# A change to a kernel

A Trainium2 kernel in Tile. Each change is traced through the code before it is run; then its result is given, and at the end why.

## The inputs

From the reference program:

~~~python
D_MODEL = 1024
BATCH = 1
SEQ = 512
DEPTH = 2
GRID_W = 64
CTX_LEN = 256
HEAD_DIM = 64
N_Q_HEADS = 8
N_KV_HEADS = 2
ATTN_WIDTH = N_Q_HEADS * HEAD_DIM
KV_WIDTH = 2 * N_KV_HEADS * HEAD_DIM
CONV_CH = D_MODEL - ATTN_WIDTH
CONF_K = 31
ROPE_AXIS_DIM = HEAD_DIM // 2
ROPE_THETA = 10000.0
Q_BLOCK = 128
EVEN_IN = ATTN_WIDTH + KV_WIDTH + 2 * CONV_CH
SC_K = 3
N_EXPERTS = 16
EC_CAPACITY = 2
EXPERT_FF = 1024
N_MOD = 6
EPS = 1e-6
N_EVEN = (DEPTH + 1) // 2
N_ODD = DEPTH // 2
kernel_name = "hybrid_attn_conformer_shortconv_ec_moe_dit"
_drawn_inputs = setup_inputs
def setup_inputs(seed: int = 0) -> dict:
    key = jax.random.key(seed)
    ks = iter(jax.random.split(key, 32))
    def nrm(shape, s):
        return jax.random.normal(next(ks), shape, jnp.float32) * s
    def gain(shape):
        return 1.0 + nrm(shape, 0.1)
    L, D, E, F = DEPTH, D_MODEL, N_EXPERTS, EXPERT_FF
    return {
        "x": nrm((BATCH, SEQ, D), 1.0),
        "c": nrm((BATCH, D), 1.0),
        "ctx": nrm((BATCH, CTX_LEN, D), 1.0),
        "c_ctx": nrm((D,), 1.0),
        "ada_w": nrm((L, D, N_MOD * D), 0.5 * D ** -0.5),
        "ada_b": nrm((L, N_MOD * D), 0.1),
        "norm1_g": gain((L, D)),
        "norm2_g": gain((L, D)),
        "ev_w_in": nrm((N_EVEN, D, EVEN_IN), D ** -0.5),
        "ev_q_g": gain((N_EVEN, HEAD_DIM)),
        "ev_k_g": gain((N_EVEN, HEAD_DIM)),
        "ev_conv_w": nrm((N_EVEN, CONF_K, CONV_CH), CONF_K ** -0.5),
        "ev_conv_b": nrm((N_EVEN, CONV_CH), 0.02),
        "ev_ln_g": gain((N_EVEN, CONV_CH)),
        "ev_ln_b": nrm((N_EVEN, CONV_CH), 0.02),
        "ev_w_out": nrm((N_EVEN, ATTN_WIDTH + CONV_CH, D), (ATTN_WIDTH + CONV_CH) ** -0.5),
        "sc_w_in": nrm((N_ODD, D, 3 * D), D ** -0.5),
        "sc_conv_w": nrm((N_ODD, SC_K, D), SC_K ** -0.5),
        "sc_w_out": nrm((N_ODD, D, D), D ** -0.5),
        "moe_w_r": nrm((L, D, E), D ** -0.5),
        "moe_w_gate": nrm((L, E, D, F), D ** -0.5),
        "moe_w_up": nrm((L, E, D, F), D ** -0.5),
        "moe_w_down": nrm((L, E, F, D), F ** -0.5),
        "final_g": gain((D,)),
    }
def setup_inputs(seed=0):
    import zlib
    import numpy as np
    out = dict(_drawn_inputs(seed))
    spreads = {}
    factors = {'ctx': 5.438,
     'ev_q_g': 8.0,
     'ev_k_g': 8.0,
     'ev_conv_b': 8.0,
     'ev_ln_g': 2.944,
     'ev_ln_b': 8.0}
    for name, (base, spread) in spreads.items():
        noise = np.random.default_rng([zlib.crc32(name.encode()), seed]).standard_normal(out[name].shape)
        drawn = base * np.exp(spread * noise) if base else spread * noise
        out[name] = jnp.asarray(drawn.astype(out[name].dtype))
    for name, factor in factors.items():
        out[name] = (out[name] * factor).astype(out[name].dtype)
    return out
~~~

## The kernel

This version passes the check below. Parts that the changes do not touch are left out, as marked.

~~~python
from contextlib import ExitStack
import concourse.bass as bass
import concourse.tile as tile
from concourse import mybir
from concourse.masks import make_identity
from concourse._compat import with_exitstack
F32 = mybir.dt.float32
BF16 = mybir.dt.bfloat16
F32R = mybir.dt.float32r
I32 = mybir.dt.int32
U32 = mybir.dt.uint32
AF = mybir.ActivationFunctionType
OP = mybir.AluOpType
AX = mybir.AxisListType
D = 1024
S = 512
KD = D // 128
NT = S // 128
NCTX = 2
NE = 16
# ... lines 21 to 23 left out
SCHED = {"order": (
    "sp1 fl0 sp2 Lkv cx fl1 fl2 sp3 u1 cf0 cf1 cf2 Lq0 rt tp0.0 tp0.1 tp0.2 tp0.3 tp0.4 tp0.5 fl3 sp4 u2 "
    "u3 fl4 cf3 cf4 cf5 tp0.6 sp5 tp0.7 tp0.8 Lu1 tp0.9 tp0.10 tp0.11 tp0.12 tp0.13 tp0.14 sp6 fl5 cf7 "
    "cf6 u4 Lg1 tp0.15 tp1.0 sp7 u5 ks kp kr0 tp1.1 tp1.2 tp1.3 tp1.4 fl6 sp8 u6 Lq1 tp1.5 tp1.6 tp1.7 "
# ... lines 28 to 40 left out
    "st17 ex17 mn3 mr3 pv16 ad16 ln5 st18 ex18 g2 pv17 ad17 st19 ex19 rs lw0 lw1 pv18 ws0 st20 ln6 ws1 "
# ... lines 42 to 45 left out
def backbone(ctx, tc, x, c, cx, c_ctx, ada_w, ada_b, norm1_g, norm2_g, ev_w_in, ev_q_g, ev_k_g,
# ... lines 47 to 51 left out
    keep = ctx.enter_context(tc.tile_pool(name="keep", bufs=1))
    ringp = ctx.enter_context(tc.tile_pool(name="ringp", bufs=5))
    bigp = ctx.enter_context(tc.tile_pool(name="bigp", bufs=9))
    wp = ctx.enter_context(tc.tile_pool(name="wp", bufs=3))
    tp = ctx.enter_context(tc.tile_pool(name="tp", bufs=11))
    pp = ctx.enter_context(tc.tile_pool(name="pp", bufs=5))
    sp = ctx.enter_context(tc.tile_pool(name="sp", bufs=4))
    psum = ctx.enter_context(tc.tile_pool(name="psum", bufs=1, space=bass.MemoryType.PSUM))
    dramp = ctx.enter_context(tc.tile_pool(name="dramp", bufs=1, space=bass.MemoryType.DRAM))
# ... lines 61 to 64 left out
    def T(shape, dt=F32):
        return tp.tile(shape, dt, tag="t", name=nm("t"))
    def BIG(shape, dt=F32):
        return bigp.tile(shape, dt, tag="big", name=nm("big"))
    def W(shape, dt=F32):
        return wp.tile(shape, dt, tag="w", name=nm("w"))
    def P3(shape, dt=F32):
        return pp.tile(shape, dt, tag="p", name=nm("p"))
    def C4(shape, dt=F32):
        return tp.tile(shape, dt, tag="t", name=nm("t"))
    def RING(shape):
        return ringp.tile(shape, F32, tag="ring", name=nm("ring"))
    slots = [0]
    def SLOT(shape):
# ... lines 79 to 81 left out
        return BIG(shape) if i == 18 or j >= 8 else RING(shape) if j < 5 else W(shape)
    def PA(shape):
        return psum.tile(shape, F32, tag="pa", name=nm("pa"), bufs=2)
    def PB(shape):
        return psum.tile(shape, F32, tag="pb", name=nm("pb"), bufs=4)
    def SM(shape, dt=F32, tag="sm", bufs=14):
        return sp.tile(shape, dt, tag=tag, name=nm("sm"), bufs=bufs)
    def K(shape, name, dt=F32):
        return keep.tile(shape, dt, tag=name, name=name)
    def bcast_rows(src, n):
        return bass.AP(tensor=src.tensor, offset=src.offset, ap=[[0, 128], [1, n]])
    early = RING([128, 2048])
    used = [0]
    def EARLY(*dims):
        n = 1
        for d in dims:
            n *= d
        a = early[:, used[0]:used[0] + n]
        used[0] += n
        if len(dims) == 1:
            return a
        names = "abc"[:len(dims)]
        return a.rearrange(f"p ({' '.join(names)}) -> p {' '.join(names)}", **dict(zip(names, dims)))
    hall = K([128, NT, D], "hall")
# ... lines 106 to 118 stand in the diff
    act.dma_start(vb[12:36], sc_conv_w.rearrange("l k (j p) -> (l k j) p", p=128))
    vc = T([128, 128])
    act.dma_start(vc[0:124], ev_conv_w.rearrange("l k (j p) -> (l k j) p", p=128))
    qkg = EARLY(128)
    pool.dma_start(qkg[:, 0:64], bcast_rows(ev_q_g, 64))
    pool.dma_start(qkg[:, 64:128], bcast_rows(ev_k_g, 64))
    cst = EARLY(2, NT, 32)
    pool.dma_start(cst[:, 0], rope_cos.rearrange("(t p) f -> p t f", p=128))
    pool.dma_start(cst[:, 1], rope_sin.rearrange("(t p) f -> p t f", p=128))
    wr = K([128, 2, KD, NE], "wr")
    for l in range(2):
# ... lines 130 to 137 stand in the diff
    dve.memset(sel, 0.0)
    for j in range(4):
        dve.memset(sel[32 * j:32 * j + 1, 0:1], 1.0)
    G5 = K([128, D], "G5")
    iota = K([128, 128], "iota")
    pool.iota(iota, pattern=[[1, 128]], base=0, channel_multiplier=0, allow_small_or_imprecise_dtypes=True)
    rid = K([128, NT, 2], "rid")
    pool.iota(rid[:, :, 1], pattern=[[128, NT]], base=0, channel_multiplier=1, allow_small_or_imprecise_dtypes=True)
    pidx = K([128, 1], "pidx")
    pool.iota(pidx, pattern=[[0, 1]], base=0, channel_multiplier=1, allow_small_or_imprecise_dtypes=True)
    tri = K([128, 128], "tri", BF16)
    dve.tensor_scalar(tri, iota, pidx, None, op0=OP.is_ge)
    ones16 = K([128, 128], "ones16", BF16)
    dve.memset(ones16, 1.0)
    def vec_T(src, n, dst):
        p = PB([128, 128])
# ... lines 154 to 168 stand in the diff
        act.copy(st, ps.rearrange("p (a b) -> p a b", b=128))
        pt = PB([128, 4, 4, 32])
        for cb in range(4):
            pe.transpose(pt[:, cb], st[:, cb, :], ident)
        for b in range(2 if l == 0 and r == 0 else 1):
            dve.tensor_tensor(
                mT[l][b][:, r * 16:(r + 1) * 16].rearrange("p (g a) -> p a g", a=4),
                pt[:, :, :, b],
                vaT[:, l * 48 + r * 16:l * 48 + (r + 1) * 16].rearrange("p (g a) -> p a g", a=4),
                op=OP.add)
    def ada_chunk(l, r, k):
        w = RING([128, 2048])
        nc.sync.dma_start(w, ada_w[l, k * 128:(k + 1) * 128, r * 2048:(r + 1) * 2048])
        return w
    def ada_vec_steps(l, rounds):
        for r in rounds:
            acc = [C4([128, 512]) for _ in range(4)]
            for k in range(KD):
                w = ada_chunk(l, r, k)
                for g in range(4):
                    wg = w[:, g * 512:(g + 1) * 512]
                    if k == 0:
                        dve.tensor_scalar(acc[g], wg, cs0[:, k:k + 1], None, op0=OP.mult)
                    else:
                        dve.scalar_tensor_tensor(acc[g], wg, cs0[:, k:k + 1], acc[g], op0=OP.mult, op1=OP.add)
                yield
            yield
            ps = PB([128, 512])
            for g in range(4):
                pe.matmul(ps[32 * g:32 * g + 32, :], ones[:, 0:32], acc[g], start=True, stop=True,
                          tile_position=(0, 32 * g))
            ada_finish(l, r, ps)
    def ada_steps(jobs, ahead):
        ws = {}
        ps = None
        for i, (l, r, k) in enumerate(jobs):
# ... lines 205 to 208 left out
            if k == 0:
                ps = PB([128, 512])
            for g in range(4):
                pe.matmul(ps[32 * g:32 * g + 32, :], csil[:, k, :], w[:, g * 512:(g + 1) * 512],
                          start=(k == 0), stop=(k == KD - 1), tile_position=(0, 32 * g))
            if k == KD - 1:
                ada_finish(l, r, ps)
            yield
    def mod_scale(l, b, g0, s0, name):
        a = K([128, KD], name)
        dve.scalar_tensor_tensor(a, mT[l][b][:, s0 * 8:s0 * 8 + 8], 1.0, vaT[:, g0:g0 + 8],
                                 op0=OP.add, op1=OP.mult)
        return a
    def diag4(col):
        dg = T([128, 4, 128])
        dve.tensor_tensor(dg, ident[:, None, :].to_broadcast([128, 4, 128]),
                          col[:, :, None].to_broadcast([128, 4, 128]), op=OP.mult)
        return dg
    def diag_rows(dg):
        p = PB([128, 512])
        pe.matmul(p, ones, dg.rearrange("p a b -> p (a b)"), start=True, stop=True)
# ... lines 230 to 233 left out
    def gate_steps(l, G2):
        dg = [diag4(mT[l][0][:, 16 + half * 4:20 + half * 4]) for half in range(2)]
        yield
        for half in range(2):
            G2.append(C4([128, 512]))
            act.copy(G2[half], diag_rows(dg[half]))
        yield
    def by_pairs(a):
        q = min(128, a.shape[1] // 2)
        return a.rearrange("p (g q b) -> p g b q", b=2, q=q)
    def router_steps(l, got):
        a2 = mod_scale(l, 0, 112 + l * 8, 4, f"a2_{l}")
        sh2 = mT[l][0][:, 24:32]
        for k in range(KD):
            pool.tensor_scalar(wra[:, k, 0:NE], wr[:, l, k], a2[:, k:k + 1], None, op0=OP.mult)
        wb = T([128, KD, NE])
        dve.tensor_tensor(wb, wr[:, l], sh2[:, :, None].to_broadcast([128, KD, NE]), op=OP.mult)
        ws = SM([128, NE])
        dve.tensor_reduce(ws, wb.rearrange("p k e -> p e k"), axis=AX.X, op=OP.add)
        yield
        pc = PB([128, NE])
        pe.matmul(pc, ones, ws, start=True, stop=True)
        cb = SM([128, NE])
        dve.tensor_copy(cb, pc)
        pq = PB([128, 2, 2, KD // 2])
        for i, v in enumerate((a2, sh2)):
            for kb in range(2):
                for half in range(2):
                    pe.matmul(pq[64 * half:64 * half + 64, i, kb], by_pairs(ident)[:, 0, kb, :],
                              v.rearrange("p (g b) -> p b g", b=2)[:, half], start=True, stop=True,
                              tile_position=(0, 64 * half))
        av = K([128, 2, KD // 2, 2], "av")
# ... lines 266 to 289 stand in the diff
        ss = SM([128, len(tiles)])
        for i, a in enumerate(tiles):
            junk = PA([128, D])
            act.activation(junk, a, AF.Square, accum_out=ss[:, i:i + 1])
        return ss
    def rstd_steps(ss, n, got):
        yield from newton_steps(SM([128, n], tag=f"nt{n}", bufs=4), ss, 1.0 / D, n, got)
    def halves_rstd_steps(ss, tiles, got):
        n = len(tiles)
        s2 = SM([128, n])
        ts_ = slice(tiles[0], tiles[0] + n)
        dve.tensor_tensor(s2, ss[:, 0, ts_], ss[:, 1, ts_], op=OP.add)
        yield from rstd_steps(s2, n, got)
    def diag_of(rstd, dg):
        n = rstd.shape[1]
        dve.tensor_tensor(dg[:, 0:n], ident[:, None, :].to_broadcast([128, n, 128]),
# ... lines 306 to 312 stand in the diff
        pool.tensor_tensor(lo, src, hi.bitcast(F32), op=OP.subtract)
    def flip(xr, dg, n, k, p, t0=0):
# ... lines 315 to 327 stand in the diff
            for k in range(KD - lag, KD):
                hook(k)
    def mm3(o, terms, first=True, last=True):
        n = len(terms)
        for i, (ah, al, bh, bl) in enumerate(terms):
            pe.matmul(o, ah, bh, start=first and i == 0, stop=False)
            pe.matmul(o, ah, bl, start=False, stop=False)
            pe.matmul(o, al, bh, start=False, stop=last and i == n - 1)
    def load_piece(src, c0, slot=None):
        w = (slot or RING)([128, KD, 256])
        nc.sync.dma_start(w, src[:, c0:c0 + 256].rearrange("(k p) n -> p k n", p=128))
        return w
    def split_cols(w, j):
        hl = W([128, 2, KD, 128], F32R)
# ... lines 342 to 347 left out
    def run_units(units, ahead=2, done=None):
# ... lines 349 to 352 left out
        for i, (_, run) in enumerate(units):
            if i + ahead < len(units):
                done[i + ahead] = units[i + ahead][0]()
            run(done.pop(i))
    def chan_mm(p, w, Hh, Hl, mid=None):
        for kh in range(2):
            mm3(p, [(w[0][:, k], w[1][:, k], Hh[k], Hl[k]) for k in range(kh * 4, kh * 4 + 4)],
                first=(kh == 0), last=(kh == 1))
            if kh == 0 and mid:
                mid()
    def tok_mm(p, w, kh, Zh, Zl, n, first, last):
        for k in range(4):
            for t in range(n):
                ts_ = slice(t * 128, (t + 1) * 128)
# ... lines 367 to 375 stand in the diff
    def fill(n):
        for _ in range(n):
            next(adas, None)
# ... lines 379 to 385 stand in the diff
    hch = [hc[:, t] for t in range(NCTX)]
    hnh = [BIG([128, 4, S], F32R) for _ in range(2)]
    hnl = [BIG([128, 4, S], F32R) for _ in range(2)]
    Hh = [hnh[k // 4][:, k % 4] for k in range(KD)]
    Hl = [hnl[k // 4][:, k % 4] for k in range(KD)]
    raws = {"u0": pu0, "g0": pg0}
    first = {}
    def first_mm(p, w):
        def f(k):
            mm3(p, [(w[0][:, k], w[1][:, k], Hh[k], Hl[k])], first=(k == 0), last=(k == KD - 1))
# ... lines 396 to 402 stand in the diff
    MID = TAPS // 2
    rest = [k for k in range(TAPS) if k not in (MID, MID - 1)]
    def tap(j, i):
        gp = gpads[j]
        if i == 0:
            pair[j] = [T([128, S]), T([128, S])]
            accs[j] = pair[j][0]
            dve.tensor_scalar(pair[j][0], gp, vcT[:, MID * 4 + j:MID * 4 + j + 1], vbT[:, j:j + 1], op0=OP.mult,
                              op1=OP.add)
            dve.memset(pair[j][1][:, 0:1], 0.0)
            dve.tensor_scalar(pair[j][1][:, 1:S], gp[:, 0:S - 1], vcT[:, MID * 4 - 4 + j:MID * 4 - 3 + j], None,
                              op0=OP.mult)
        elif i < TAPS - 1:
# ... lines 416 to 418 left out
            dve.scalar_tensor_tensor(acc, gp[:, a + k - MID:b + k - MID], vcT[:, k * 4 + j:k * 4 + j + 1], acc,
# ... lines 420 to 431 left out
    qt = BIG([128, NT, 512])
    kvt = BIG([128, NT + NCTX, 256])
    ck = {}
    def load(name, c0):
        raws[name] = load_piece(win, c0)
    for i, (n_, c0) in enumerate((("kv", 512), ("q0", 0), ("u1", 1024), ("g1", 1536), ("q1", 256))):
        E(f"L{n_}", [], lambda n_=n_, c0=c0: load(n_, c0))
    def glu_units(j):
        def run_u(w):
            if j == 0:
                ck["u"] = first_p
                return
            ck["u"] = PB([128, S])
            chan_mm(ck["u"], w, Hh, Hl)
        def run_g(w):
            psg = PB([128, S])
# ... lines 448 to 454 stand in the diff
    def ctx_prep():
        ck["d"] = rstd_diag(hch, BIG([128, NCTX, 128]))
# ... lines 457 to 463 stand in the diff
    def kv_unit(kh):
        def run(w):
            if kh == 0:
                ck["p"] = PA([128, NT, 256])
                ck["c"] = PA([128, NCTX, 256])
            tok_mm(ck["p"], w, kh, Hh, Hl, NT, kh == 0, kh == 1)
            tok_mm(ck["c"], w, kh, [ck["h"][:, k] for k in range(KD)], [ck["l"][:, k] for k in range(KD)], NCTX,
                   kh == 0, kh == 1)
            if kh == 1:
                act.copy(kvt[:, 0:NT], ck["p"])
                act.copy(kvt[:, NT:NT + NCTX], ck["c"])
        return (lambda: split_rows(raws["kv"], kh), run)
    def q_unit(i, kh):
        def run(w):
            if kh == 0:
                ck["p"] = PA([128, NT, 256])
            tok_mm(ck["p"], w, kh, Hh, Hl, NT, kh == 0, kh == 1)
            if kh == 1:
                act.copy(qt[:, :, i * 256:(i + 1) * 256], ck["p"])
        return (lambda: split_rows(raws[f"q{i}"], kh), run)
    rs = {}
    def head_rstd(tag, srcs, nhead):
        n = len(srcs) * nhead
        ss = SM([128, n], tag=f"ss{tag}", bufs=1)
        for t, a in enumerate(srcs):
            sq = T([128, nhead, 64])
            act.activation(sq, a.rearrange("p (a b) -> p a b", b=64), AF.Square)
# ... lines 491 to 497 stand in the diff
        head_rstd(f"q{half}", [qt[:, t, half * 256:(half + 1) * 256] for t in range(NT)], 4)
    tabs = []
    def rope_tables():
        for i in range(2):
            tb = G5[:, i * 512:(i + 1) * 512].rearrange("p (a b c) -> p a b c", a=4, b=NT)
            g1 = qkg[:, i * 64:i * 64 + 32]
            g2 = qkg[:, i * 64 + 32:i * 64 + 64]
            for n_, (cs, g) in enumerate(((0, g1), (1, g2), (0, g2), (1, g1))):
                pool.tensor_tensor(tb[:, n_], cst[:, cs], g[:, None, :].to_broadcast([128, NT, 32]), op=OP.mult)
            tabs.append(tb)
    def rope(x1, x2, tb, u, d1, d2):
        pool.tensor_tensor(u[0], x1, tb[0], op=OP.mult)
# ... lines 510 to 512 left out
        pool.tensor_tensor(d1, u[0], u[1], op=OP.subtract)
        pool.tensor_tensor(d2, u[2], u[3], op=OP.add)
    kab = [BIG([128, 2048], F32R) for _ in range(2)]
    KA, KB = [b[:, 0:1536].rearrange("p (a b) -> p a b", a=2) for b in kab]
    KZ = [kab[1][:, 1536:2048], kab[0][:, 1536:1792]]
    def next_head():
        for z, ks_ in zip(KZ, (slice(0, S), slice(S, NK * 128))):
            dve.tensor_copy(z[0:64], KB[0:64, 1, ks_].bitcast(F32))
    dve.tensor_copy(KB[64:128], ones[64:128, 0:1][:, :, None].to_broadcast([64, 2, (NT + NCTX) * 128]))
    QT = [BIG([128, 4, S], F32R) for _ in range(2)]
    NK = NT + NCTX
    kk = {}
    def k_prep():
        kn = kk["n"] = P3([128, NK, 2, 64])
        dve.tensor_tensor(kn, kvt[:, :, 0:128].rearrange("p t (a b) -> p t a b", b=64),
                          rs["k"].rearrange("p (t a) -> p t a", a=2)[:, :, :, None].to_broadcast([128, NK, 2, 64]),
                          op=OP.mult)
        kr = kk["r"] = P3([128, NK, 2, 64])
        dve.tensor_tensor(kr[:, NT:].rearrange("p t a b -> p (t a) b"), kn[:, NT:].rearrange("p t a b -> p (t a) b"),
                          qkg[:, 64:128][:, None, :].to_broadcast([128, 2 * NCTX, 64]), op=OP.mult)
    def no_rows():
        for z in KZ:
            dve.tensor_scalar(z[64:128], ones[64:128, 0:1].to_broadcast([64, z.shape[1]]), 0.0, None, op0=OP.mult)
    def k_rope(a):
        kn, kr = kk["n"], kk["r"]
        u = T([128, 4, NT, 32])
        rope(kn[:, 0:NT, a, 0:32], kn[:, 0:NT, a, 32:64], [tabs[1][:, i] for i in range(4)],
             [u[:, i] for i in range(4)], kr[:, 0:NT, a, 0:32], kr[:, 0:NT, a, 32:64])
    def k_halves(t):
        k2 = kk[t] = T([128, 2, 3, 64], F32R)
        src = kk["r"][:, t]
        act.copy(k2[:, :, 0:2], src[:, :, None, :].to_broadcast([128, 2, 2, 64]))
        dve.tensor_tensor(k2[:, :, 2], src, k2[:, :, 0].bitcast(F32), op=OP.subtract)
    def k_flip(t):
        k2 = kk[t]
        p = PB([128, 2, 2, 128])
        for kv in range(2):
            pe.transpose(p[:, kv, 0], k2[:, kv, 0:2].bitcast(F32).rearrange("p a b -> p (a b)"), ident)
            pe.transpose(p[0:64, kv, 1], k2[:, kv, 2].bitcast(F32), ident)
# ... lines 552 to 555 left out
    E("ks", ["u5"], k_stats)
    E("kn", [], no_rows)
    E("kp", ["ks"], k_prep)
# ... lines 559 to 564 left out
    def q_prep(half, t):
        hs = slice(half * 4, half * 4 + 4)
# ... lines 567 to 569 left out
        dve.tensor_tensor(qn, qt[:, t].rearrange("p (a b) -> p a b", b=64)[:, hs],
                          rs[f"q{half}"][:, t * 4:t * 4 + 4][:, :, None].to_broadcast([128, 4, 64]), op=OP.mult)
        u = T([128, 4, 4, 32])
        rope(qn[:, :, 0:32], qn[:, :, 32:64], [tabs[0][:, i, t][:, None, :].to_broadcast([128, 4, 32]) for i in range(4)],
             [u[:, i] for i in range(4)], qr[:, :, 0:32], qr[:, :, 32:64])
    def q_halves(half, t):
        q2 = T([128, 4, 2, 64], F32R)
        act.copy(q2[:, :, 0], qq[half, t])
        dve.tensor_tensor(q2[:, :, 1], qq[half, t], q2[:, :, 0].bitcast(F32), op=OP.subtract)
        qq[half, t] = q2
    def q_flip(half, t):
        q2 = qq[half, t]
        p = PB([128, 4, 128])
        for i in range(4):
            pe.transpose(p[:, i], q2[:, i].bitcast(F32).rearrange("p a b -> p (a b)"), ident)
        act.copy(QT[half][:, :, t * 128:(t + 1) * 128], p)
    for half in range(2):
        E(f"qs{half}", [f"u{(7, 11)[half]}"], lambda half=half: q_stats(half))
        for t in range(NT):
            E(f"qp{half}{t}", [f"qs{half}", "rt"], lambda half=half, t=t: q_prep(half, t))
# ... lines 590 to 593 left out
    src = ("u0", "g0", "u0", "g0", "kv", "kv", "q0", "q0", "u1", "g1", "q1", "q1", "u1", "g1")
    ws = dict(first)
    def split_unit(i):
        ws[i] = units[i][0]()
    for i in range(1, 14):
        E(f"sp{i}", [f"sp{i - 1}"] * (i > 1) + ([f"L{src[i]}"] if src[i] not in ("u0", "g0") else []),
          lambda i=i: split_unit(i))
        E(f"u{i}", [f"sp{i}"] + [f"u{i - 1}"] * (i > 1) + [f"cf{k}" for k in range(KD)] * (i == 4),
          lambda i=i: units[i][1](ws.pop(i)))
    units[0][1](ws.pop(0))
    def ln_steps():
        def fold(srcs):
            p = PB([128, S])
            for j in range(4):
                pe.matmul(p[32 * j:32 * j + 32], ones[:, 0:32], srcs[j], start=True, stop=True,
                          tile_position=(0, 32 * j))
            sm_ = T([128, S])
# ... lines 611 to 613 left out
        pm = PB([128, S])
        pe.matmul(pm, sel[:, 0:1].to_broadcast([128, 128]), part, start=True, stop=True)
        mean = T([128, S])
# ... lines 617 to 622 left out
        sqs = [T([128, S]) for _ in range(4)]
        for j in range(4):
            act.activation(sqs[j], accs[j], AF.Square)
# ... lines 626 to 628 left out
        pv = PB([128, NT])
        for t in range(NT):
            pe.matmul(pv[:, t:t + 1], part[:, t * 128:(t + 1) * 128], sel[:, 0:1], start=True, stop=True)
        rstd = newton(SM([128, NT], tag="nt4", bufs=4), pv, 1.0 / S, NT)
        yield
        py = diag_rows(diag4(rstd))
        yy = T([128, S])
# ... lines 636 to 644 left out
    def ln_tail(j):
        act.activation(accs[j], accs[j], AF.Silu, scale=vbT[:, 4 + j:5 + j], bias=vbT[:, 8 + j:9 + j])
        dve.tensor_copy(gh[:, j], accs[j])
        dve.tensor_tensor(gl[:, j], accs[j], gh[:, j].bitcast(F32), op=OP.subtract)
    NP = 4
    mm = [EARLY(NT, 64) for _ in range(2)]
    for m_ in mm:
        pool.memset(m_, 0.0)
    msk = K([128, 2], "msk")
# ... lines 654 to 658 left out
    def score(pr, n_, t):
        hh = 2 * pr + n_
        g = hh // 4
        ts_ = slice(t * 128, (t + 1) * 128)
# ... lines 663 to 665 left out
        if pr == 0:
            s_ = PA([128, 2, S])
            sb[pr, n_, t] = sf = s_.rearrange("p a b -> p (a b)")[:, 0:NK * 128]
            mm2(sf[:, 0:S], slice(0, S))
            mm2(sf[:, S:NK * 128], slice(S, NK * 128))
            return
        sb[pr, n_, t] = PB([128, S])
        mm2(sb[pr, n_, t], slice(0, S))
        if t % 2 == 0:
            sb[hh] = PB([128, 2, 256])
        mm2(sb[hh][:, t % 2], slice(S, NK * 128))
    def reduce(pr, n_, t):
        if pr not in mx:
            mx[pr] = SM([128, 2, 2, NT], bufs=2, tag="mx")
# ... lines 680 to 684 left out
    def max_neg(pr):
# ... lines 686 to 688 left out
        hi = m_[:, :, 0:4].rearrange("p t (n w) -> p n w t", w=2)
        dve.tensor_scalar(hi[:, :, 0].bitcast(F32R), v[:, :, 0], -1.0, None, op0=OP.mult)
        dve.scalar_tensor_tensor(hi[:, :, 1].bitcast(F32R), v[:, :, 0], -1.0, hi[:, :, 0], op0=OP.mult,
                                 op1=OP.subtract)
    def max_rows(pr):
        m_ = mm[pr % 2]
        p = PB([128, S])
# ... lines 696 to 714 left out
    def apply_v(pr, kt):
# ... lines 716 to 722 left out
        if kt == NK - 1:
            po = pos[pr]
# ... lines 725 to 795 left out
    def out_proj(l, wout, zh, zl, ow, G2, halves=(0, 1), extra=None, before=(), done=None):
# ... lines 797 to 823 left out
        hT = {}
# ... lines 825 to 839 left out
        after = {(1, 1): [(logits_flip, 0)], (2, 0): [(logits_mm, 0), (logits_flip, 1)], (3, 0): [(logits_mm, 1)],
                 (3, 1): [(logits_flip, 2)]}
# ... lines 842 to 851 left out
    def moe(l, setup, route):
# ... lines 853 to 861 left out
        ss = SM([128, NT])
# ... lines 863 to 888 left out
        for r in range(8):
            src = work[r and 1 + (r - 1) % 2]
            dve.max(out=g8[:, r * 8:(r + 1) * 8], in_=src)
            if r < 7:
                dve.match_replace(out=work[1 + r % 2], in_to_replace=g8[:, r * 8:(r + 1) * 8], in_values=src,
                                  imm_value=-1.0)
        rev = T([128, 64])[0:64]
# ... lines 896 to 898 left out
        thr = SM([128, 1])[0:64]
        dve.tensor_reduce(thr, rev, axis=AX.X, op=OP.min)
        pk = PB([128, 2, 2, 2, 32])
        for m, op in enumerate((OP.is_gt, OP.is_ge)):
            dve.tensor_scalar(work[1 + m], work[0], thr, None, op0=op)
            for b in range(2):
                pe.transpose(pk[:, m, b].rearrange("p a b -> p (a b)"), work[1 + m][:, b * 128:(b + 1) * 128],
                             ident[0:64, 0:64])
        more = SM([128, 1])[0:64]
        dve.tensor_scalar(rev, rev, thr, 0.0, op0=OP.is_gt, op1=OP.add, accum_out=more)
        larger = SM([128, NE], BF16, tag="larger", bufs=1)[0:NE]
        dve.tensor_scalar(larger, ident[0:NE, 0:NE], more[0:NE], None, op0=OP.mult)
        taken = SM([128, NT, 2, NE], BF16, tag="taken", bufs=1)
        for m in range(2):
            o = taken[:, :, m].rearrange("p (h b) e -> p h b e", h=2)
            src = pk[:, m].rearrange("p b h e -> p h b e")[:, :, :, 0:NE]
            if m == 0:
                dve.tensor_copy(o, src)
            else:
                dve.tensor_tensor(o, src, taken[:, :, 0].rearrange("p (h b) e -> p h b e", h=2), op=OP.subtract)
        pr_ = PB([128, NT, 2, NE])
# ... lines 920 to 925 left out
        place = T([128, NT, 2, NE])
        dve.tensor_tensor(place, pr_, taken, op=OP.mult)
        slot = SM([128, NT, NE], tag="sel", bufs=2)
        dve.tensor_tensor(slot, place[:, :, 0], place[:, :, 1], op=OP.add)
        rows = {}
        def fetch(pair, m_):
            if "xg" not in rows:
                rows["xg"] = BIG([128, 2, D])
            pi = PB([128, 2])
            for t in range(NT):
                pe.matmul(pi, m_[:, t], rid[:, t], start=(t == 0), stop=(t == NT - 1))
            inv = SM([128, 1])
            at = SM([128, 1], U32)
            dve.tensor_copy(inv, pi[:, 0:1])
            dve.tensor_copy(at, pi[:, 1:2])
            xg = rows["xg"][:, pair % 2]
            rows[pair] = xg, inv
            pool.indirect_dma_start(xg, None, hd, bass.IndirectOffsetOnAxis(ap=at, axis=0))
        def scale_rows(pair):
            xg, inv = rows[pair]
            act.activation(xg, xg, AF.Copy, scale=inv)
        def turn(pair):
            pa = [PA([128, 4, 128]) for _ in range(2)]
            xs = [C4([128, 4, 128]) for _ in range(2)]
            xg, _ = rows.pop(pair)
            for k in range(KD):
                pe.transpose(pa[k // 4][:, k % 4], by_pairs(xg)[:, k // 2, k % 2], ident)
            for k in range(KD):
# ... lines 954 to 956 left out
        def one_hot(pair, scale=None):
            m_ = T([128, NT, 128])
            for t in range(NT):
                for par in range(2):
                    e = 2 * pair + par
                    o = m_[:, t, par * 64:par * 64 + 64]
                    if scale is None:
# ... lines 964 to 968 left out
        def spread(pair, m_):
            p = PB([128, NT, 128])
            for t in range(NT):
                pe.transpose(p[:, t], m_[:, t], ident)
            C = T([128, S], F32R)
            act.copy(C, p.rearrange("p a b -> p (a b)"))
            pg = PB([128, 2])
            for t in range(NT):
                pe.matmul(pg, m_[:, t], af[:, 2 * (t % 2) + t // 2, 2 * pair:2 * pair + 2], start=(t == 0), stop=(t == NT - 1))
            gate = SM([128, 1])
# ... lines 979 to 981 left out
        def split_out(y, gate, yh, yl, dhs):
            for dh in dhs:
                act.activation(yh[:, dh], y[:, dh], AF.Copy, scale=gate)
                dve.scalar_tensor_tensor(yl[:, dh], y[:, dh], gate, yh[:, dh].bitcast(F32), op0=OP.mult,
                                         op1=OP.subtract)
        def gather(Pm):
            pa = [PA([128, 4, 128]) for _ in range(2)]
            xs = [C4([128, 4, 128]) for _ in range(2)]
            def part(ks):
                for k in ks:
# ... lines 992 to 994 left out
                for k in ks:
# ... lines 996 to 998 left out
        def scatter(C, yh, yl, tiles=range(NT), dhs=range(2), beside=iter(())):
            for t in tiles:
                for dh in dhs:
                    ds = slice(dh * 512, (dh + 1) * 512)
                    p = PB([128, 512])
                    for y in (yh, yl):
                        pe.matmul(p, C[:, t * 128:(t + 1) * 128], y[:, dh], start=(y is yh), stop=(y is yl))
                    dve.tensor_tensor(h[t][:, ds], h[t][:, ds], p, op=OP.add)
                    next(beside, None)
        def chunks(src, e):
            for kk in range(0, KD, 2):
                if slots[0] in (2, 3):
                    slots[0] += 1
                    ws = [P3([128, D]) for _ in range(2)]
                    for k in range(2):
                        nc.sync.dma_start(ws[k], src[l, e, kk * 128:(kk + 2) * 128, :]
                                          .rearrange("(p k) n -> k p n", k=2)[k])
                else:
                    w = SLOT([128, 2, D])
                    nc.sync.dma_start(w.rearrange("p k n -> p (k n)"), src[l, e, kk * 128:(kk + 2) * 128, :]
                                      .rearrange("(p k) n -> p (k n)", k=2))
                    ws = [w[:, k] for k in range(2)]
                for k in range(2):
                    yield kk + k, ws[k]
        def halves(ps, lhs, w, k):
            for f in range(2):
                pe.matmul(ps[64 * f:64 * f + 64, :], lhs, w[:, f * 512:(f + 1) * 512], start=(k == 0),
                          stop=(k == KD - 1), tile_position=(0, 64 * f))
# ... lines 1027 to 1030 left out
        for pair in range(NE // 2):
            for par in range(2):
                e = pair * 2 + par
                ps_ = slice(par * 64, par * 64 + 64)
                pgu = []
                for src in (moe_w_gate, moe_w_up):
                    ps = PB([128, 512])
                    for k, w in chunks(src, e):
                        if k == 6 and par == 0 and src is moe_w_gate:
                            hot = one_hot(pair)
                        if k == 6 and par == (not pair) and src is moe_w_up and pair + 1 < NE // 2:
                            fetch(pair + 1, one_hot(pair + 1))
                        if e == 0 and src is moe_w_gate:
                            for ks in early.get(k, ()):
                                part(ks)
                        halves(ps, xs[k // 4][:, k % 4, ps_], w, k)
                    pgu.append(ps)
                sl = T([128, 512])
                act.activation(sl, pgu[0], AF.Silu)
                hid = T([128, 4, 128])
                dve.tensor_tensor(hid, sl.rearrange("p (a b) -> p a b", b=128),
                                  pgu[1].rearrange("p (a b) -> p a b", b=128), op=OP.mult)
                if e == 0:
                    row_bcast(mT[l][0][:, 40:48], [G5[:, 0:512], G5[:, 512:1024]])
                if par == 0:
                    C, gate = spread(pair, hot)
                ph = PB([128, 4, 128])
                for j in range(4):
                    pe.transpose(ph[:, j], by_pairs(hid.rearrange("p a b -> p (a b)"))[:, j // 2, j % 2], ident)
                hT = P3([128, 4, 128])
                act.copy(hT, ph)
# ... lines 1062 to 1067 left out
                po = PB([128, 512])
                for k, w in chunks(moe_w_down, e):
                    if par == 0 and prev is not None:
                        scatter(*prev, (k // 2,), (k % 2,))
                    halves(po, hT[:, k % 4, (k // 4) * 64:(k // 4) * 64 + 64], w, k)
                    if k == 5 and par == 1:
                        xs = turn(pair + 1)
                for dh in range(2):
                    hs = slice(64 * dh, 64 * dh + 64)
                    ds = slice(dh * 512, (dh + 1) * 512)
                    dve.tensor_tensor(y[ps_, dh], po[hs], G5[hs, ds], op=OP.mult)
            prev = (C, *(P3([128, 2, 512], F32R) for _ in range(2)))
            if pair + 1 < NE // 2:
                split_out(y, gate, *prev[1:], range(2))
        ss = SM([128, 2, NT])
        def down_half(dh):
            po = PB([128, 512])
            for kk in (0, 4):
                w = SLOT([128, 4, 512])
                for g in range(2):
                    r0 = (kk + 2 * g) * 128
# ... lines 1089 to 1097 stand in the diff
        def second_half(tiles, beside=iter(())):
            for t in tiles:
                scatter(*prev, (t,), (1,), beside)
                squares(1, t)
            return ss
        down_half(0)
        scatter(*prev, range(2), (0,))
        down_half(1)
        scatter(*prev, range(2, NT), (0,))
        for t in range(NT):
            squares(0, t)
        return second_half
    last = moe(0, wout["r"], route0)
    praw = {}
    for i in range(3):
        praw[i] = load_piece(sc_w_in[0], (D, 2 * D, 0)[i], BIG)
    a1 = mod_scale(1, 0, 104, 1, "a1_1")
    first = {0: split_cols(praw[0], 0)}
    dg1 = T([128, NT, 128])
    ss = last((0, 1))
    def diag_steps(tiles):
        got = []
        yield from halves_rstd_steps(ss, tiles, got)
        diag_of(got[0], dg1[:, tiles[0]:])
    steps = diag_steps((0, 1))
    last((2, 3), steps)
    for _ in steps:
        pass
    for _ in diag_steps((2, 3)):
        pass
    hnh = [BIG([128, 4, S], F32R) for _ in range(2)]
    hnl = [BIG([128, 4, S], F32R) for _ in range(2)]
    Hh = [hnh[k // 4][:, k % 4] for k in range(KD)]
    Hl = [hnl[k // 4][:, k % 4] for k in range(KD)]
    first_p = PA([128, S])
    xT = {}
    def x_flipped(k):
        if k % 4 == 0:
            for j in range(k, k + 4):
                xT[j] = flip(h, dg1, 2, j, PB([128, S]))
            for j in range(k, k + 4):
                flip(h, dg1, NT, j, xT[j], 2)
        return xT[k]
    modulate(x_flipped, a1, mT[1][0][:, 0:8], lambda k: Hh[k], lambda k: Hl[k], first_mm(first_p, first[0]))
# ... lines 1142 to 1152 left out
    def sc_unit(j, i):
        def prep():
            if j % 2 == 0 and j:
                praw[i] = load_piece(sc_w_in[0], (D, 2 * D, 0)[i] + (j // 2) * 256)
            return split_cols(praw[i], j % 2)
        def run(w):
            late = (gates, router)[3 * j + i - 20] if 3 * j + i in (20, 21) else iter(())
            next(late, None)
            if j or i:
                p = PB([128, S])
                chan_mm(p, w, Hh, Hl)
            else:
                p = first_p
            next(ada1, None)
            next(late, None)
            if i == 0:
                cur["c"] = T([128, S])
                act.copy(cur["c"], p)
            elif i == 1:
                gp = T([128, S])
                dve.tensor_tensor(gp, cur["c"], p, op=OP.mult)
                y = cur["y"] = T([128, S])
                dve.tensor_scalar(y, gp, vbT[:, 20 + j:21 + j], None, op0=OP.mult)
                for k, a, b in ((0, 1, S), (2, 0, S - 1)):
                    dve.scalar_tensor_tensor(y[:, a:b], gp[:, a + k - 1:b + k - 1], vbT[:, 12 + k * 8 + j:13 + k * 8 + j],
                                             y[:, a:b], op0=OP.mult, op1=OP.add)
            else:
                if j % 4 == 0:
                    zhb[j // 4] = BIG([128, 4, S], F32R)
                    zlb[j // 4] = BIG([128, 4, S], F32R)
# ... lines 1183 to 1185 left out
                dve.tensor_tensor(zl[j], y, zh[j].bitcast(F32), op=OP.subtract)
        return prep, run
    route1 = out_proj(1, sc_w_out[0], zh, zl, {}, lambda: cur["G2"],
                      before=[sc_unit(j, i) for j in range(KD) for i in range(3)], done=first)
    last = moe(1, cur["r"], route1)
    fg = BIG([128, D])
    pool.dma_start(fg, bcast_rows(final_g, D))
    hf = [BIG([128, D]) for _ in range(NT)]
    lo_, up = slice(0, 512), slice(512, D)
    for t in range(NT):
        pool.tensor_tensor(hf[t][:, lo_], h[t][:, lo_], fg[:, lo_], op=OP.mult)
    def finish_steps(ss, tiles):
        got = []
        yield from halves_rstd_steps(ss, tiles, got)
        for i, t in enumerate(tiles):
            rstd = got[0][:, i:i + 1]
# ... lines 1202 to 1207 left out
    ss = last((0, 1))
    for t in (0, 1):
        pool.tensor_tensor(hf[t][:, up], h[t][:, up], fg[:, up], op=OP.mult)
    steps = finish_steps(ss, (0, 1))
    last((2, 3), steps)
    for _ in steps:
        pass
    for _ in finish_steps(ss, (2, 3)):
        pass
_INS = ['x', 'c', 'ctx', 'c_ctx', 'ada_w', 'ada_b', 'norm1_g', 'norm2_g', 'ev_w_in', 'ev_q_g', 'ev_k_g',
        'ev_conv_w', 'ev_conv_b', 'ev_ln_g', 'ev_ln_b', 'ev_w_out', 'sc_w_in', 'sc_conv_w', 'sc_w_out',
        'moe_w_r', 'moe_w_gate', 'moe_w_up', 'moe_w_down', 'final_g', 'rope_cos', 'rope_sin']
_OUTS = [((1, 512, 1024), 'float32')]
def _rope_tables():
# ... lines 1222 to 1225 left out
    inv = _np.power(f(10000.0), -_np.arange(0, 32, 2).astype(f) / f(32)).astype(f)
    ang = _np.concatenate([row[:, None] * inv, col[:, None] * inv], axis=-1).astype(f)
    return _np.cos(ang).astype(f), _np.sin(ang).astype(f)
def kernel(**inputs):
# ... lines 1230 to 1238 left out
    for name in _INS:
        a = _np.ascontiguousarray(inputs[name])
        arrays[f"in_{name}_dram"] = a
        args.append(nc.dram_tensor(f"in_{name}_dram", a.shape, _mybir.dt.from_np(a.dtype), kind="ExternalInput").ap())
    for i, (shape, dtype) in enumerate(_OUTS):
        dt = _mybir.dt.from_np(_np.dtype(dtype))
        args.append(nc.dram_tensor(f"out_{i}_dram", shape, dt, kind="ExternalOutput").ap())
# ... lines 1246 to 1248 left out
    got = tuple(r.results[0][f"out_{i}_dram"] for i in range(len(_OUTS)))
    return got[0]
~~~

## The check

Each version is built for the chip and then run in the instruction-level simulator with its race detector on. The run must end, and the outputs must be finite and agree with the reference within bounds. A version can fail by a data race, a semaphore race, a deadlock, NaN or inf, wrong values, a read of memory that it has not written, or a refusal by the build. The simulator fills memory that was never written with NaN and refuses most reads of bytes that still belong to an earlier tile. Tile gives a tile its slot at its first write; tiles of one tag take their slots in the order in which the code first writes them, while other ready work may be reordered; a deadlock over slots is found when the kernel is built.

## Change 1, to the kernel above

~~~diff
--- before.py
+++ after.py
@@ -106,13 +106,16 @@
     h = [hall[:, t] for t in range(NT)]
     for t in range(NT):
         nc.sync.dma_start(h[t], x[0, t * 128:(t + 1) * 128, :])
+    vd = T([128, 128])
+    act.dma_start(vd[0:8], c.rearrange("l (j p) -> (l j) p", p=128))
+    act.dma_start(vd[8:16], c_ctx.rearrange("(j p) -> j p", p=128))
+    ident = K([128, 128], "ident")
+    make_identity(nc, ident)
     va = T([128, 128])
     act.dma_start(va[0:96], ada_b.rearrange("l (j p) -> (l j) p", p=128))
     act.dma_start(va[96:112], norm1_g.rearrange("l (j p) -> (l j) p", p=128))
     act.dma_start(va[112:128], norm2_g.rearrange("l (j p) -> (l j) p", p=128))
     vb = T([128, 128])
-    act.dma_start(vb[36:44], c.rearrange("l (j p) -> (l j) p", p=128))
-    act.dma_start(vb[44:52], c_ctx.rearrange("(j p) -> j p", p=128))
     act.dma_start(vb[0:4], ev_conv_b.rearrange("l (j p) -> (l j) p", p=128))
     act.dma_start(vb[4:8], ev_ln_g.rearrange("l (j p) -> (l j) p", p=128))
     act.dma_start(vb[8:12], ev_ln_b.rearrange("l (j p) -> (l j) p", p=128))
@@ -130,8 +133,6 @@
         pool.dma_start(wr[:, l], moe_w_r[l].rearrange("(k p) e -> p k e", p=128))
     wra = K([128, KD, 32], "wra")
     pool.memset(wra, 0.0)
-    ident = K([128, 128], "ident")
-    make_identity(nc, ident)
     ones = K([128, 128], "ones")
     dve.memset(ones, 1.0)
     sel = K([128, 2], "sel")
@@ -154,15 +155,20 @@
         pe.transpose(p[:, 0:n], src[0:n, :], ident[0:n, 0:n])
         dve.tensor_copy(dst, p[:, 0:n])
         return dst
-    vbT = vec_T(vb, 52, K([128, 52], "vbT"))
-    vaT = vec_T(va, 128, K([128, 128], "vaT"))
-    vcT = vec_T(vc, 124, EARLY(124))
     csil = EARLY(KD, 32)
     dve.memset(csil, 0.0)
     cs0 = K([128, KD], "cs0")
-    act.activation(cs0, vbT[:, 36:44], AF.Silu)
-    act.activation(csil[:, :, 0], vbT[:, 36:44], AF.Silu)
-    act.activation(csil[:, :, 1], vbT[:, 44:52], AF.Silu)
+    pd = PB([128, 128])
+    pe.transpose(pd[:, 0:16], vd[0:16, :], ident[0:16, 0:16])
+    act.activation(csil[:, :, 0], pd[:, 0:8], AF.Silu)
+    act.activation(csil[:, :, 1], pd[:, 8:16], AF.Silu)
+    act.activation(cs0, pd[:, 0:8], AF.Silu)
+    ss0 = SM([128, NT])
+    for t in range(NT):
+        act.activation(PA([128, D]), h[t], AF.Square, accum_out=ss0[:, t:t + 1])
+    vaT = K([128, 128], "vaT")
+    vbT = K([128, 36], "vbT")
+    vcT = EARLY(124)
     mT = [[K([128, 48], f"mT{l}{b}") for b in range(2)] for l in range(2)]
     def ada_finish(l, r, ps):
         st = T([128, 4, 128])
@@ -266,24 +272,27 @@
         dve.tensor_copy(av.rearrange("p i g b -> p i b g"), pq)
         got += [av[:, 0].rearrange("p g b -> p (g b)"), av[:, 1].rearrange("p g b -> p (g b)"), cb]
         yield
-    def newton_steps(v, ss, inv, n, got):
+    def newton_steps(v, ss, inv, n, got, beside=False):
         dve.tensor_scalar(v, ss, inv, EPS, op0=OP.mult, op1=OP.add)
         ii = SM([128, n], I32, tag=f"nt{n}", bufs=4)
         dve.tensor_scalar(ii, v.bitcast(I32), 1, None, op0=OP.logical_shift_right)
         yield
-        y = SM([128, n], tag=f"nt{n}", bufs=4)
+        if beside:
+            pn = PB([128, 2, n])
+            y, t = pn[:, 0], pn[:, 1]
+        else:
+            y, t = [SM([128, n], tag=f"nt{n}", bufs=4) for _ in range(2)]
         dve.tensor_scalar(y.bitcast(I32), ii, -1.0, float(0x5F3759DF), op0=OP.mult, op1=OP.add)
         dve.tensor_scalar(v, v, -0.5, None, op0=OP.mult)
-        t = SM([128, n], tag=f"nt{n}", bufs=4)
         for _ in range(3):
             dve.tensor_tensor(t, y, y, op=OP.mult)
             dve.tensor_tensor(t, t, v, op=OP.mult)
             yield
             dve.scalar_tensor_tensor(y, t, 1.5, y, op0=OP.add, op1=OP.mult)
         got.append(y)
-    def newton(v, ss, inv, n):
+    def newton(v, ss, inv, n, beside=False):
         got = []
-        for _ in newton_steps(v, ss, inv, n, got):
+        for _ in newton_steps(v, ss, inv, n, got, beside):
             pass
         return got[0]
     def sum_squares(tiles):
@@ -306,7 +315,7 @@
                           rstd[:, :, None].to_broadcast([128, n, 128]), op=OP.mult)
     def rstd_diag(tiles, dg):
         n = len(tiles)
-        diag_of(newton(SM([128, n], tag=f"nt{n}", bufs=4), sum_squares(tiles), 1.0 / D, n), dg)
+        diag_of(newton(SM([128, n], tag=f"nt{n}", bufs=4), sum_squares(tiles), 1.0 / D, n, True), dg)
         return dg
     def split(hi, lo, src):
         act.copy(hi, src)
@@ -315,13 +324,13 @@
         for t in range(t0, n):
             pe.matmul(p[:, t * 128:(t + 1) * 128], xr[t][:, k * 128:(k + 1) * 128], dg[:, t], start=True, stop=True)
         return p
-    def modulate(src, a, sh, hi, lo, hook=None, ks=range(KD), lag=2):
+    def modulate(src, a, sh, hi, lo, hook=None, ks=range(KD), lag=2, F=None):
         for k in ks:
             p = src(k)
-            f = T([128, p.shape[1]])
+            f = (F or T)([128, p.shape[1]])
             act.activation(f, p, AF.Identity, scale=a[:, k:k + 1], bias=sh[:, k:k + 1])
             dve.tensor_copy(hi(k), f)
-            (pool if k % 2 else dve).tensor_tensor(lo(k), f, hi(k).bitcast(F32), op=OP.subtract)
+            (pool if k % 2 and F is None else dve).tensor_tensor(lo(k), f, hi(k).bitcast(F32), op=OP.subtract)
             if hook and k >= lag:
                 hook(k - lag)
         if hook:
@@ -367,9 +376,17 @@
                 z = kh * 4 + k
                 mm3(p[:, t], [(Zh[z][:, ts_], Zl[z][:, ts_], w[0][:, k], w[1][:, k])],
                     first=(first and k == 0 and t % 2 == 0), last=(last and k == 3 and t % 2 == 1))
-    dg0 = rstd_diag(h, T([128, NT, 128]))
+    dg0 = T([128, NT, 128])
+    diag_of(newton(SM([128, NT], tag="nt4", bufs=4), ss0, 1.0 / D, NT), dg0)
     xT = [BIG([128, 4, S]) for _ in range(2)]
     for i, _ in enumerate(ada_steps([(0, 0, k) for k in range(KD)], 0)):
+        if i == 2:
+            vec_T(va, 128, vaT)
+        if i == 5:
+            pu0 = load_piece(ev_w_in[0], 768, BIG)
+        if i == 6:
+            vec_T(vb, 36, vbT)
+            vec_T(vc, 124, vcT)
         for k in {3: (0, 1), 4: (2, 3), 5: (4, 5), 6: (6, 7)}.get(i, ()):
             (act.copy if k % 2 else dve.tensor_copy)(xT[k // 4][:, k % 4], flip(h, dg0, NT, k, PB([128, S])))
     adas = ada_steps([(0, r, k) for r in (1, 2) for k in range(KD)] + [(1, 0, k) for k in range(KD)], 2)
@@ -379,7 +396,6 @@
     a1 = mod_scale(0, 0, 96, 1, "a1_0")
     ac = mod_scale(0, 1, 96, 1, "ac_0")
     win = ev_w_in[0]
-    pu0 = load_piece(win, 768, BIG)
     pg0 = load_piece(win, 1280, BIG)
     hc = BIG([128, 2, D])
     nc.sync.dma_start(hc, cx[0].rearrange("(t p) d -> p t d", p=128))
@@ -396,7 +412,7 @@
         return f
     first[0] = split_cols(raws["u0"], 0)
     first_p = PB([128, S])
-    modulate(lambda k: xT[k // 4][:, k % 4], a1, mT[0][0][:, 0:8], lambda k: Hh[k], lambda k: Hl[k], first_mm(first_p, first[0]))
+    modulate(lambda k: xT[k // 4][:, k % 4], a1, mT[0][0][:, 0:8], lambda k: Hh[k], lambda k: Hl[k], first_mm(first_p, first[0]), F=PB)
     gpads = [None] * 4
     accs = [None] * 4
     pair = {}
@@ -448,7 +464,7 @@
             chan_mm(psg, w, Hh, Hl)
             sg = T([128, S])
             act.activation(sg, psg, AF.Sigmoid)
-            gpads[j] = T([128, S])
+            gpads[j] = ck["u"]
             dve.tensor_tensor(gpads[j], ck["u"], sg, op=OP.mult)
         return [(lambda: split_cols(raws[f"u{j // 2}"], j % 2), run_u),
                 (lambda: split_cols(raws[f"g{j // 2}"], j % 2), run_g)]
@@ -457,7 +473,7 @@
         ck["h"] = BIG([128, KD, 256], F32R)
         ck["l"] = BIG([128, KD, 256], F32R)
     def ctx_flip(k):
-        modulate(lambda k: flip(hch, ck["d"], NCTX, k, PB([128, 256])), ac, mT[0][1][:, 0:8], lambda k: ck["h"][:, k], lambda k: ck["l"][:, k], ks=[k])
+        modulate(lambda k: flip(hch, ck["d"], NCTX, k, PB([128, 256])), ac, mT[0][1][:, 0:8], lambda k: ck["h"][:, k], lambda k: ck["l"][:, k], ks=[k], F=PB)
     E("cx", [], ctx_prep)
     for k in range(KD):
         E(f"cf{k}", ["cx"], lambda k=k: ctx_flip(k))
@@ -491,7 +507,7 @@
             dve.tensor_reduce(ss[:, t * nhead:(t + 1) * nhead], sq, axis=AX.X, op=OP.add)
         vv = SM([128, n], tag=f"nt{tag}", bufs=1)
         rs[tag] = SM([128, n], tag=f"rs{tag}", bufs=1)
-        dve.tensor_copy(rs[tag], newton(vv, ss, 1.0 / 64, n))
+        dve.tensor_copy(rs[tag], newton(vv, ss, 1.0 / 64, n, True))
     def k_stats():
         head_rstd("k", [kvt[:, t, 0:128] for t in range(NT + NCTX)], 2)
     def q_stats(half):
@@ -1089,9 +1105,14 @@
                     nc.sync.dma_start(w[:, 2 * g:2 * g + 2], moe_w_down[l, e, r0:r0 + 256, dh * 512:(dh + 1) * 512]
                                       .rearrange("(p k) n -> p k n", k=2))
                 for k in range(4):
-                    pe.matmul(po[ps_], hT[:, k, (kk // 4) * 64:(kk // 4) * 64 + 64], w[:, k], start=(kk + k == 0),
-                              stop=(kk + k == KD - 1), tile_position=(0, 64))
-            dve.tensor_tensor(y[ps_, dh], po[ps_], G5[ps_, dh * 512:(dh + 1) * 512], op=OP.mult)
+                    for q in range(2):
+                        pe.matmul(po[64 * q:64 * q + 64, 0:256], hT[:, k, (kk // 4) * 64:(kk // 4) * 64 + 64],
+                                  w[:, k, q * 256:q * 256 + 256], start=(kk + k == 0), stop=(kk + k == KD - 1),
+                                  tile_position=(0, 64 * q))
+            for q in range(2):
+                qs = slice(64 * q, 64 * q + 64)
+                dve.tensor_tensor(y[ps_, dh, q * 256:q * 256 + 256], po[qs, 0:256],
+                                  G5[qs, dh * 512 + q * 256:dh * 512 + q * 256 + 256], op=OP.mult)
             split_out(y, gate, *prev[1:], (dh,))
         def squares(dh, t):
             act.activation(PA([128, 512]), h[t][:, dh * 512:(dh + 1) * 512], AF.Square, accum_out=ss[:, dh, t:t + 1])
~~~

### Trace

1. The hunks in order.
 - Loads: `vd` is a new T tile for `c` and `c_ctx`, `ident` is built earlier, and `vb` loses rows 36 to 51.
 - Vectors: `pd` is a new PB tile, and `csil` and `cs0` read it. `ss0` is computed early through PA tiles. `vaT`, `vbT` and `vcT` are named first and filled later.
 - Newton: with `beside`, `y` and `t` move from SM tiles to a PB tile `pn`.
 - `rstd_diag` passes True.
 - `modulate` gains `F`, and with it the low-part subtract leaves pool.
 - The first ada round: `dg0` comes from `ss0`; `vec_T` runs at i == 2 and 6; `pu0` loads at i == 5.
 - The later `pu0` load is removed, and `first_mm`'s `modulate` gets `F=PB`.
 - `gpads[j] = ck["u"]` keeps a PSUM tile.
 - `ctx_flip` gets `F=PB`, and `head_rstd` passes True.
 - `down_half` is split into two column tiles.

2. Are all rows of `vd` and `vb` written before their transposes? `vd[0:8]` and `vd[8:16]` are loaded, and `pe.transpose(pd[:, 0:16], vd[0:16, :], ident[0:16, 0:16])` reads just those 16. `vb` gets 0:4, 4:8, 8:12 and 12:36, so `vec_T(vb, 36, vbT)` reads 36 written rows. The largest later column is `13 + k * 8 + j` with k = 2, j = 7, an end of 36. This closes.

3. Is any late vector read early? `ada_finish(0, 0, ps)` reads `vaT[:, 0:16]`. It runs in the job with k = 7, before that job's yield, so at i = 7. `vec_T(va, 128, vaT)` is traced after the yield i = 2. `vbT` and `vcT` are filled after i = 6; their printed readers are in the taps and later. `pu0` is bound at i = 5 and read by `raws = {"u0": pu0, ...}` afterwards. Every name has its writer first.

4. Are `csil` and `cs0` the same values? `pd[:, 0:8]` is `c` by k and `pd[:, 8:16]` is `c_ctx`, which were columns 36:44 and 44:52 before. `dve.memset(csil, 0.0)` precedes them in the trace. ScalarE reading PSUM is legal. Equal.

5. `ss0`: four `act.activation(PA([128, D]), h[t], AF.Square, accum_out=...)`, each into a tile of two banks and each filling its own column. `newton(..., ss0, 1.0 / D, NT)` leaves `beside` False, so `dg0` uses SM tiles as before. PA with two buffers takes four banks and PB with four takes four, eight in all; no new tag appears.

6. `modulate` with `F=PB`: does pool meet PSUM? The choice is `(pool if k % 2 and F is None else dve)`, so with F given it is always dve. `dve.tensor_copy(hi(k), f)` has one PSUM input, and the subtract takes `f` from PSUM and `hi(k)` from SBUF. `act.activation(f, p, ...)` writes fp32 to PSUM. No operand rule is broken here.

7. `gpads[j] = ck["u"]`: the product is in place, `dve.tensor_tensor(gpads[j], ck["u"], sg, ...)`, same index for same index, with `sg` in SBUF. The printed taps read `gp` from PSUM with a scalar in SBUF and `acc` in a T tile, one PSUM input each, all on dve. Some tap lines are left out, so nothing is asserted of them.

8. Can the four PB slots jam? After `u3`, `gpads[0]` and `gpads[1]` are live, and the ada `ps` may be open, since `fl` lines are left out. `cf3` then wants a flip tile and an F tile: five for four slots. The F write must wait for a release. The remaining `tp0` taps read `gpads[0]`, `vcT` and their own T tiles; they depend on neither `cf3` nor its F tile. Ready DVE work may be reordered ahead, so those taps finish and free the slot. The printed lines show no cycle here, only pressure.

9. `down_half`: for q = 0 and 1 the output is `po[64 * q:64 * q + 64, 0:256]` with `tile_position=(0, 64 * q)`. The start flags fall on quadrants 0-1 and 2-3, so neither clears the other's bits. Columns `w[:, k, q * 256:q * 256 + 256]` go to `y[ps_, dh, q * 256:...]`, multiplied by G5 at `dh * 512 + q * 256`. With `par` = 1, `ps_` is 64:128; for q = 0 the inputs start at partition 0 and the output at 64, a shift `po[hs]` into `y[ps_, dh]` also makes. Both column halves are covered, over k = 0..7.

10. Now `newton_steps` with `beside`. `pn = PB([128, 2, n])` and `y, t = pn[:, 0], pn[:, 1]`, both in PSUM. The first write, `dve.tensor_scalar(y.bitcast(I32), ii, ...)`, has a 4-byte output and an SBUF source, so it is legal. Then comes `dve.tensor_tensor(t, y, y, op=OP.mult)`: how many tensor inputs are in PSUM? Two. The Trainium skill's PSUM page says a VectorE instruction may take at most one tensor input from PSUM; given two, trn2 reads the second as zeros and reports no error.

11. By that rule, trip 1: `t = y * 0 = 0`. `dve.tensor_tensor(t, t, v, ...)` has one PSUM input, and 0 times v is 0. Then `dve.scalar_tensor_tensor(y, t, 1.5, y, op0=OP.add, op1=OP.mult)` again has two PSUM tensors, `t` and `y`; the second reads as zero, so `y = 1.5 * 0 = 0`. Trips 2 and 3 keep zero. The intended result is a reciprocal square root.

12. Does it reach a result? `head_rstd` copies it by `dve.tensor_copy(rs[tag], newton(vv, ss, 1.0 / 64, n, True))`, so `rs["k"]` and `rs["q..."]` become zero. `k_prep` and `q_prep` multiply by them, so queries and keys vanish and the softmax turns uniform. `rstd_diag(hch, ...)` also gives a zero diagonal, so the context rows become only the shift. All finite, and far off given gains of 8 on `ev_q_g` and `ev_k_g`.

13. Could it show otherwise? A refusal by the builder of two PSUM inputs is possible, as is a simulator that reads both normally; the printed lines settle neither. The rule names silent zeros, not an error. Bank order between engines on `pn` is Tile's to serialize.

14. Weighing: the only broken rule found is the pair of PSUM inputs in `t, y, y` and `y, t, 1.5, y`, met on every schedule, first in `rstd_diag` for the context. The PSUM-resident `gpads` is the other tight place, eased by independent taps. The forecast is finite wrong values, with a refusal by the build next.

Verdict before the run: it gives wrong values (chance of passing: 36 in 100).

### Result

The version was refused by the build.

~~~text
AssertionError: tensor_tensor: in0 and in1 cannot both be in PSUM; an instruction reads at most one non-scalar input from PSUM (copy one to SBUF first)
  line 472, in ctx_prep: ck["d"] = rstd_diag(hch, BIG([128, NCTX, 128]))
  line 318, in rstd_diag: diag_of(newton(SM([128, n], tag=f"nt{n}", bufs=4), sum_squares(tiles), 1.0 / D, n, True), dg)
  line 295, in newton: for _ in newton_steps(v, ss, inv, n, got, beside):
  line 288, in newton_steps: dve.tensor_tensor(t, y, y, op=OP.mult)
~~~

## Trying a fix

Step 10 found this fault: `t, y, y` is the `tensor_tensor` refused at line 288, reached through `ctx_prep`. Only `y` in SBUF cures that square. With `t` left in PSUM, the update `y, t, 1.5, y`, the same slip, also reads one PSUM tensor.

~~~diff
--- before.py
+++ after.py
@@ -278,9 +278,6 @@
         dve.tensor_scalar(ii, v.bitcast(I32), 1, None, op0=OP.logical_shift_right)
         yield
-        if beside:
-            pn = PB([128, 2, n])
-            y, t = pn[:, 0], pn[:, 1]
-        else:
-            y, t = [SM([128, n], tag=f"nt{n}", bufs=4) for _ in range(2)]
+        y = SM([128, n], tag=f"nt{n}", bufs=4)
+        t = PB([128, n]) if beside else SM([128, n], tag=f"nt{n}", bufs=4)
         dve.tensor_scalar(y.bitcast(I32), ii, -1.0, float(0x5F3759DF), op0=OP.mult, op1=OP.add)
         dve.tensor_scalar(v, v, -0.5, None, op0=OP.mult)
~~~

With `beside`, the square reads SBUF twice, and the product with `v` and the update each read only `t` from PSUM. `y` returns to its `nt` tag of four buffers, which held it before, and `t` takes the one PB slot that `pn` took. The refusal hid everything traced later: the PSUM-resident `gpads` beside the F tiles of `ctx_flip` press on four PB slots, and some tap lines are left out. A pass is the likelier outcome. Chance of passing: 75 in 100.

The patched version deadlocked.

~~~text
DeadlockException: Deadlock detected!
Tile pb106_592 (needed by I-593, InstActivation from kernel.py::328) is waiting for a slot of tag 'pb' of pool 'psum' (bufs=4); all of that tag's slots are held by pb101_530, pb105_589, pb49_311, pb72_395.
Tile ring112_619 (needed by I-620, InstDMACopy from kernel.py::344) is waiting for a slot of tag 'ring' of pool 'ringp' (bufs=5); all of that tag's slots are held by ring104_583, ring1_83, ring74_403, ring96_495, ring99_521.
If the tiles on a line above must be live at the same time, raise bufs= for their tag or give some of them another tag.
  line 1264, in kernel: with _tile.TileContext(nc) as tc:
~~~

### A second try, on top of the first

The PSUM refusal is gone; the first patch held, and the deadlock was hidden behind it. I-593, the activation at line 328, writes `modulate`'s F tile pb106. By the printed order, the four `pb` slots are likely `first_p` kept as `gpads[0]` (pb49), the open ada `ps` (pb72), `gpads[1]` from `u2` (pb101) and `cf3`'s flip (pb105). The activation reads the flip, so that slot cannot free first; `gpads[0]` is read until later taps, and the ada `ps` closes at k = 7. The ring line, likely `Lu1`, is stalled as well. `gpads[j] = ck["u"]` set this off: it turns brief products into long holders. A repair has to return the long-lived gated rows to SBUF. That keeps `F=PB` for the brief modulated tiles, which dropping `F` from `ctx_flip` would not.

~~~diff
--- before.py
+++ after.py
@@ -462,5 +462,5 @@
             sg = T([128, S])
             act.activation(sg, psg, AF.Sigmoid)
-            gpads[j] = ck["u"]
+            gpads[j] = T([128, S])
             dve.tensor_tensor(gpads[j], ck["u"], sg, op=OP.mult)
         return [(lambda: split_cols(raws[f"u{j // 2}"], j % 2), run_u),
~~~

At `cf3` the PB tiles are then the ada `ps`, the flip and F, three for four slots; `u2` and `u3` need the ada `ps`, `ck["u"]` and `psg`. The T tag gets back the gated tiles that it held before the change, while F tiles leave it. The remaining risk is the PB tile `t` of `head_rstd` at left-out points of the schedule, and a numeric or ordering fault that the build has hidden so far. Chance of passing: 82 in 100.

The patched version passed the check.

The pass confirms that `t` may stay in PSUM and that the build finds no deadlock; the patched version was not run on a chip. The patch cures both faults and gives up PSUM-resident `gpads`. "Only `y` in SBUF" is too strong: copying one operand to SBUF would also do. So is "has to return" as far as `cf3` goes: dropping `F=PB` from `ctx_flip` also leaves four tiles there; this count says nothing of later points of the schedule. The slot owners named as likely rest on left-out lines.

## Why change 1 failed

The rule for the first fault comes from the message: a VectorE instruction takes at most one non-scalar input from PSUM, and the Trainium skill's PSUM page states the same limit. Before the change `y = SM(...)` and `t = SM(...)` lay in SBUF, so neither the square nor the update read PSUM.

The rule for the second fault is about slots: a tile's first write waits for a slot of its tag, so tiles of one tag that are live together must not outnumber its `bufs`. Before the change `gpads[j]` and `modulate`'s `f` were both T tiles, and `ck["u"]` needed its PB slot only until the product with `sg` was made.

The trace in hindsight. Steps 10 and 11 found the right lines: `dve.tensor_tensor(t, y, y, op=OP.mult)`, and the later `y, t, 1.5, y`. The error is in step 13 and the weighing. They took the page's account of silent zeros as what the check would show, and called a refusal merely possible. The operands' memory space is fixed when the instruction is built, since `pn` comes from `PB`, so a builder can test it; the check lists a refusal by the build among the ways to fail. A rule broken on printed operands should have put refusal ahead of computed zeros. Steps 11 and 12 describe values that no program computed.

Step 9 closed the output shift by pointing to `po[hs]` into `y[ps_, dh]`, a line of the passing code; the patched version leaves `down_half` alone and passed.

Step 8 counted five tiles for four PB slots and then let the jam go, because ready taps might run ahead and free `gpads[0]`. The first try's run deadlocked over PB with `modulate`'s activation waiting, so that relief did not come. The step leaned on a reordering that no printed line promises. Step 14 repeated it as "eased by independent taps".

To carry over. When a change moves a VectorE temporary into PSUM, count the tensor inputs from PSUM in every instruction that reads it, including one tile named twice; more than one is refused by the build. When a change gives a tile another tag or a longer life, count the tiles of that tag that are live together at each first write. Where they outnumber `bufs`, do not count on a possible reordering to free a slot.
